# A change to a kernel

A Trainium2 kernel in raw Bass. Each change is traced through the code before it is run; then its result is given, and at the end why.

## The inputs

From the reference program:

~~~python
D_MODEL = 1024
BATCH = 1
SEQ = 128
DEPTH = 2
DEC_BATCH = 1
DEC_SEQ = 512
PAST_LEN = 128
GRID_W = 64
N_BRANCH = 4
BRANCH_W = 256
CONV_W = 3
GQA_HEADS = 4
GQA_KV_HEADS = 2
GQA_GROUP = GQA_HEADS // GQA_KV_HEADS
GQA_HEAD_DIM = 64
RET_HEADS = 4
RET_KEY_DIM = 64
RET_VAL_DIM = 64
RET_CHUNK = 128
DIFF_HEADS = 4
DIFF_HEAD_DIM = 32
Q_BLOCK = 128
ROPE_THETA = 10000.0
EPS = 1e-6
GQA_Q_W = GQA_HEADS * GQA_HEAD_DIM
GQA_KV_W = GQA_KV_HEADS * GQA_HEAD_DIM
RET_QK_W = RET_HEADS * RET_KEY_DIM
RET_V_W = RET_HEADS * RET_VAL_DIM
DIFF_QK_W = DIFF_HEADS * 2 * DIFF_HEAD_DIM
DIFF_V_W = DIFF_HEADS * 2 * DIFF_HEAD_DIM
IN_WIDTHS = (
    BRANCH_W, BRANCH_W, BRANCH_W, BRANCH_W,
    GQA_Q_W, GQA_KV_W, GQA_KV_W, BRANCH_W,
    RET_QK_W, RET_QK_W, RET_V_W, BRANCH_W,
    DIFF_QK_W, DIFF_QK_W, DIFF_V_W, BRANCH_W,
)
IN_W = sum(IN_WIDTHS)
kernel_name = "hybrid_prefix_diffusion_step"
~~~

The reference program's inputs, by name, type and shape:

~~~text
x_prompt: float32 [1, 128, 1024]
x_sample: float32 [1, 512, 1024]
cache_gqa_k: float32 [1, 2, 128, 2, 64]
cache_gqa_v: float32 [1, 2, 128, 2, 64]
cache_diff_k: float32 [1, 2, 128, 4, 2, 32]
cache_diff_v: float32 [1, 2, 128, 4, 64]
state_ret: float32 [1, 2, 2, 4, 64, 64]
c: float32 [1, 1024]
c_ctx: float32 [1024]
w_ada: float32 [2, 1024, 3072]
b_ada: float32 [2, 3072]
norm_gain: float32 [2, 1024]
w_in: float32 [2, 1024, 3840]
conv_w: float32 [2, 3, 256]
gqa_q_gain: float32 [2, 64]
gqa_k_gain: float32 [2, 64]
ret_decay: float32 [2, 2, 4]
diff_lambda: float32 [2, 4, 32]
diff_norm_gain: float32 [2, 64]
w_branch: float32 [2, 4, 256, 1024]
w_mgate: float32 [2, 1024, 4096]
w_out: float32 [2, 1024, 1024]
final_gain: float32 [1024]
~~~

## The kernel

This version passes the check below. Parts that the changes do not touch are left out, as marked.

~~~python
import math
from contextlib import ExitStack
import concourse.bass as bass
import concourse.mybir as mybir
from concourse.alu_op_type import AluOpType as ALU
ACT = mybir.ActivationFunctionType
AX = mybir.AxisListType
F32 = mybir.dt.float32
F32R = mybir.dt.float32r
P = 128
DM = 1024
KT = DM // P
DEPTH = 2
NT = 5
TOK = NT * P
HALF = TOK // 2
GRID_W = 64
RAW = 2
EARLY = 4
CW = 256
WK = KT + 2
EPS = 1e-6
KEYS = 5 * P
CTX_KEYS = 5
O_SCALE = 2.0 ** -30
LAMBDA_INIT = [0.8 - 0.6 * math.exp(-0.3 * l) for l in range(DEPTH)]
A_BG, A_CG, A_IN, A_GATE = 0, 256, 512, 768
B_Q, B_KV, B_GATE = 1024, 1280, 1536
C_Q, C_K, C_V, C_GATE = 1792, 2048, 2304, 2560
D_Q, D_K, D_V, D_GATE = 2816, 3072, 3328, 3584
R_GAIN, R_BADA, R_CONV, R_CTX, R_C, R_END = 0, 16, 64, 76, 84, 92
C_ID, C_ONE, C_RF, C_GF, C_RB, C_GB, C_POS, C_HALF, C_END = 0, 128, 256, 384, 512, 640, 768, 772, 780
ROPE_B, ROPE_D = 4 * 2 * 64, 4 * 2 * 32
class Step:
    def __init__(self, kind, l=0, br="", t=0, h=0, n=0, kt=0, what="", part=0, comps=(), src="", col=0, branch=None,
                 c=0, blk=0, half=0, j=0, pi=0, dest="", b=0, k=0, q=0, of=None):
        self.of = of
        self.kind, self.l, self.br, self.t, self.h, self.n, self.kt = kind, l, br, t, h, n, kt
        self.what, self.part, self.comps, self.src, self.col, self.branch = what, part, comps, src, col, branch
        self.c, self.blk, self.half, self.j, self.pi, self.dest, self.b, self.k, self.q = c, blk, half, j, pi, dest, b, k, q
def spread(main, side):
    out, at = [], 0
    for i, m in enumerate(main):
        out += m
        upto = (i + 1) * len(side) // len(main)
        for s in side[at:upto]:
            out += s
        at = upto
    return out
def staged(rows):
    n = max(g for g, _, _ in rows) + 1
    out = [[] for _ in range(n)]
    for g, _, steps in sorted(rows, key=lambda r: (r[0], r[1])):
        out[g] += steps
    return out
def key_groups(l, br):
    rows = []
    for i, kt in enumerate([0, CTX_KEYS, 1, 2, 3, 4]):
        rows.append((i, 5, [Step("cat", l=l, br=br, what="k", kt=kt)]))
        rows.append((i + 1, 0, [Step("turn", l=l, br=br, what="k", kt=kt)]))
    return staged(rows)
# ... lines 62 to 110 left out
def make_plan():
    plan = []
    n_chunk = [0]
    def chunk(l, src, col, branch=None):
        c = Step("load", l=l, n=n_chunk[0], src=src, col=col, branch=branch)
        n_chunk[0] += 1
        return c
    def pieces(c):
        return [Step("split", l=c.l, n=c.n, part=i, of=c) for i in range(4 if c.branch is None else 5)]
    early = [Step("asplit", l=0, c=c, q=1) for c in range(8)]
    later = [(0, c) for c in range(8, 12)] + [(1, c) for c in range(12)]
    for l in range(DEPTH):
        phases = []
        def tok(src, col, dest):
            c = chunk(l, src, col)
            return c, [[Step("ztok", l=l, n=c.n, t=t, dest=dest)] for t in range(NT)]
        def feat(col, dest):
            c = chunk(l, "w_in", col)
            return c, [[Step("zfeat", l=l, n=c.n, blk=b, half=h, dest=dest)] for b in range(2) for h in range(2)]
        def gates(i, pi, q):
            c = chunk(l, "w_mgate", i * DM + q * CW, branch=i)
            return c, [[Step("gate", l=l, n=c.n, blk=b, half=h),
                        Step("branch", l=l, n=c.n, blk=b, half=h, j=2 * q + b, pi=pi)]
                       for b in range(2) for h in range(2)]
        p1 = [tok("w_in", D_K, "dk"), tok("w_in", D_Q, "dq")]
# ... lines 136 to 147 left out
        def units(ch):
            out = []
            for c, us in ch:
                for k, u in enumerate(us):
                    out += [[("chunk", c, 2, 1)] * (k == 0) + [Step("pass", l=l, n=c.n, q=0, of=u[0])], [Step("pass", l=l, n=c.n, q=1, of=u[0])], u]
            return out
        def pair(two):
            (ck, _), (cq, _) = two
            k, q = units(two[:1]), units(two[1:])
            k[0][0], q[0] = ("chunk", ck, 1, 1), q[0][1:]
            q[9] = [("chunk", cq, 1, 1)] + q[9]
            kt, qt = ([sum(x[3 * t:3 * t + 3], []) for t in range(NT)] for x in (k, q))
            out = [kt[0]]
            for t in range(NT - 1):
                out += [kt[t + 1], qt[t]]
            return out + [qt[NT - 1]]
        body = []
        u = units(p1)
        flat = lambda groups: [s for g in groups for s in g]
        if l == 0:
            for c in range(8):
                body += [early[c]] + [Step("hstat", l=l, t=c - 1)] * (1 <= c < 6) + [Step("xscale", l=l, t=c - 2)] * (2 <= c < 7)
                body += ([Step("adat", l=0, c=c - 1)] if c else []) + [Step("ada", l=0, c=c, of=early[c])]
            body += [Step("adat", l=0, c=7), Step("scales", l=l), p1[0][0], *pieces(p1[0][0]), Step("hturn", l=l, t=0), Step("hturn", l=l, t=1)]
        pr = pair(p1[:2])
        for i, unit in enumerate(pr):
            body += unit
            if i % 2 == 0 and 2 + i // 2 < NT and (l == 0 or 2 + i // 2 >= 3):
                t = 2 + i // 2
                body += [Step("xscale", l=l, t=t + 1)] * (l > 0 and t + 1 < NT) + [Step("hturn", l=l, t=t)]
        body += [Step("decays")] * (l == 0)
        u = units(pa)
        for t in range(1, NT):
            u[2 * t - 1] = u[2 * t - 1] + [Step("vec", l=l, br="D", t=t, part=1)]
        if l == 0:
            for i in range(4 * DEPTH):
                u[8 + 2 * i] = u[8 + 2 * i] + [Step("mask", l=i // 4, h=i % 4)]
# ... lines 185 to 255 left out
    return number(out)
def number(plan):
    n = dict.fromkeys(("big", "big_act", "out", "bk", "tg", "tp", "hturn", "to", "sc", "maps", "exps", "rscore",
                       "adat", "pieces", "raw", "pow", "es", "head", "comb", "cat", "hstat", "ysplit", "msplit", "mod",
                       "qturn", "kdecay", "qdecay", "ada", "asplit", "vec", "bkd"), 0)
    raw_total = [0] * EARLY
    chunk_used = {}
    pieces_of, es_turn, head_to, qslot_sc, last_big = {}, {}, {}, {}, {}
    raws, comb_of, v_tiles = {}, {}, {}
    for s in plan:
        k = s.kind
        s.before = dict(n)
        if k in ("load", "asplit"):
            s.raw = n["raw"]
            s.slot = s.raw % (EARLY if k == "asplit" and s.q == 1 else RAW)
            s.last = raws.get(s.slot)
            raws[s.slot] = s
            raw_total[s.slot] += 32 if k == "load" and s.branch is not None else 16
            s.raw_target = raw_total[s.slot]
            n["raw"] += 1
            if k == "asplit":
                s.a = n["asplit"]
                n["asplit"] += 1
        if k == "split":
            s.rows = (2 * s.part, 2 * s.part + 2)
            s.used = chunk_used.get(s.n - 2)
            n["pieces"] += 1
            s.of.last_piece = s.piece = n["pieces"]
            pieces_of[s.n] = n["pieces"]
        if k == "ada":
            s.a = n["ada"]
            n["ada"] += 1
            assert s.of.a == s.a
        if k in ("ztok", "zfeat", "gate", "out"):
            s.big = n["big"]
            s.bank = s.big % 2
            s.pieces = pieces_of[s.n]
            s.bank_free = last_big.get(s.bank)
            n["big"] += 1
            chunk_used[s.n] = (n["big"], chunk_used.get(s.n, (0, 0))[1])
            if k == "out":
                n["out"] += 1
                last_big[s.bank] = ("out", n["out"])
            else:
# ... lines 300 to 396 left out
        if s.kind in ("oturn", "rout"):
# ... lines 398 to 408 left out
        if s.kind in ("hstat", "ystat"):
# ... lines 410 to 413 left out
def build(nc, t_in, t_out, x_mid, gate_rows):
    plan = make_plan()
    ctx = ExitStack()
    with ctx:
        def sb(name, shape, dt=F32):
            return ctx.enter_context(nc.sbuf_tensor(name, shape, dt))
        def bank(name, cols=512):
            return ctx.enter_context(nc.psum_tensor(name, [P, cols], F32))
        def sem(name):
            return ctx.enter_context(nc.semaphore(name))
        h_hi = sb("h_hi", [P, KT, TOK], F32R)
        h_lo = sb("h_lo", [P, KT, TOK], F32R)
        w_raw = sb("w_raw", [P, RAW, WK, CW])
        w_hi = sb("w_hi", [P, 2, WK, CW], F32R)
        w_lo = sb("w_lo", [P, 2, WK, CW], F32R)
        merged = sb("merged", [P, KT, TOK])
        za = sb("za", [P, NT, 512])
        zv = sb("zv", [P, NT + 1, 256])
        k_stack = sb("k_stack", [P, 8, 6 * P], F32R)
        q_stack = sb("q_stack", [P, 2, 4, P], F32R)
        work = sb("work", [P, 4 * TOK + 2 * TOK + 1024])
        y_hi = sb("y_hi", [P, 2, TOK], F32R)
        y_lo = sb("y_lo", [P, 2, TOK], F32R)
        gy = sb("gy", [P, 2, TOK])
        tg = sb("tg", [P, 2, HALF])
        ra = sb("ra", [P, 512])
        rb = sb("rb", [P, 512])
# ... lines 441 to 445 left out
        rope_b = sb("rope_b", [P, 4, 2, 64])
        rope_d = sb("rope_d", [P, 4, 2, 32])
        cols = sb("cols", [P, R_END])
        cond_w = sb("cond_w", [P, 2 * KT + 32])
        mod = sb("mod", [P, DEPTH, 24, 2])
        gs = sb("gs", [P, KT, 2])
        qk_gain = sb("qk_gain", [P, DEPTH, 2, 64])
        d_gain = sb("d_gain", [P, DEPTH, 64])
        neg_lam = sb("neg_lam", [P, DEPTH])
        lg = sb("lg", [P, DEPTH, 2, 4])
# ... lines 456 to 468 left out
        ident, ones = cst[:, 0:P], cst[:, P:2 * P]
        E, PT, CAT = 0, 4 * TOK, 6 * TOK
        catb = work[:, CAT:CAT + 1024]
        x_res = [za[:, 0:2, :].rearrange("p a b -> p (a b)"), za[:, 2:4, :].rearrange("p a b -> p (a b)"),
                 zv[:, 0:4, :].rearrange("p a b -> p (a b)"), work[:, E:E + 1024],
                 work[:, E + 1024:E + 2048]]
        gate_bc = work[:, PT:PT + 2048].rearrange("p (c n) -> p c n", c=2)
        final_gain = merged[:, 0:2, :].rearrange("p a b -> p (a b)")[:, 0:DM]
        mflat = merged[:, :, :].rearrange("p a b -> p (a b)")
        x_scaled = lambda l, t: mflat[:, (t % 2) * DM:(t % 2 + 1) * DM] if l else x_res[t]
        def raw_slot(i):
            return w_raw[:, i, 0:KT, :] if i < RAW else mflat[:, KT * CW * (i - RAW):KT * CW * (i - RAW + 1)].rearrange("p (k n) -> p k n", k=KT)
        def raw_rows(s):
            a, b = s.rows
            return raw_slot(s.of.slot)[:, a:b, :] if b <= KT else w_raw[:, s.of.slot, a:b, :]
        hf = [mflat[:, 2 * DM:3 * DM], mflat[:, 3 * DM:4 * DM]]
        squares = mflat[:, 4 * DM:5 * DM]
        cond = cond_w[:, 0:2 * KT].rearrange("p (k c) -> p k c", c=2)
# ... lines 487 to 489 left out
        shape_c = work[:, PT:PT + C_HALF - C_RF]
# ... lines 491 to 498 left out
        G = [bank("G0"), bank("G1")]
        BK = bank("BK")
        S = bank("S", 1024)
        TP = bank("TP", 1024)
        TO = bank("TO")
# ... lines 504 to 506 left out
        ada_used = sem("ada_used")
        mask_exp, mask_done = sem("mask_exp"), sem("mask_done")
        params_in, consts_in, cache_in = sem("params_in"), sem("consts_in"), sem("cache_in")
        x_in, xr_in = [sem(f"x_in{t}") for t in range(NT)], sem("xr_in")
        state_in, gain_in = sem("state_in"), sem("gain_in")
        hi_done, lo_done = sem("hi_done"), sem("lo_done")
        big_done, big_evac, out_evac = sem("big_done"), sem("big_evac"), sem("out_evac")
        bk_done, bk_evac, tg_used = sem("bk_done"), sem("bk_evac"), sem("tg_used")
        tp_done, tp_evac, h_half = sem("tp_done"), sem("tp_evac"), sem("h_half")
        to_done, to_evac = sem("to_done"), sem("to_evac")
        sc_done, max_ready, exp_done, sm_done, comb_done = sem("sc_done"), sem("max_ready"), sem("exp_done"), sem("sm_done"), sem("comb_done")
        cat_hi, cat_lo = sem("cat_hi"), sem("cat_lo")
        pow_ask, pow_done = sem("pow_ask"), sem("pow_done")
        sq_done, xs_done = sem("sq_done"), sem("xs_done")
        hh_done, hl_done = sem("hh_done"), sem("hl_done")
        y_ready, yh_done, yl_done = sem("y_ready"), sem("yh_done"), sem("yl_done")
        mh_done, ml_done = sem("mh_done"), sem("ml_done")
        onorm_done = sem("onorm_done")
        kdec_done, qdec_done, scan_done = sem("kdec_done"), sem("qdec_done"), sem("scan_done")
        gate_out, gate_in = sem("gate_out"), sem("gate_in")
        x_added, x_new, stored, cache_out = sem("x_added"), sem("x_new"), [sem(f"stored{t}") for t in range(NT)], sem("cache_out")
        y_stored = sem("y_stored")
        dve_step, act_step = sem("dve_step"), sem("act_step")
        setup_act, setup_dve, setup_pe, mod_done = sem("setup_act"), sem("setup_dve"), sem("setup_pe"), sem("mod_done")
        vec_done = sem("vec_done")
        x_tile = lambda l, t: (x_mid[t * P:(t + 1) * P, :] if l else
                               t_in["x_prompt"][0] if t == 0 else t_in["x_sample"][0, (t - 1) * P:t * P, :])
# ... lines 534 to 545 left out
        def raw_chunk(s):
            w = t_in["w_ada" if s.kind == "asplit" else s.src][s.l]
            col = s.c * CW if s.kind == "asplit" else s.col
            return w[:, col:col + CW].rearrange("(k p) c -> p k c", p=P)
        block = ctx.enter_context(nc.Block())
        @block.sync
        def _(sp):
            sp.dma_start(table[R_CTX:R_C, :], t_in["c_ctx"].rearrange("(r c) -> r c", c=P)).then_inc(tables_in, 16)
            sp.dma_start(table[R_C:R_END, :], t_in["c"].rearrange("b (r c) -> (b r) c", c=P)).then_inc(tables_in, 16)
            sp.dma_start(cst[:, :], t_in["consts"][:, 0:256]).then_inc(tables_in, 16)
            sp.dma_start(table[R_GAIN:R_BADA, :], t_in["norm_gain"].rearrange("l (r c) -> (l r) c", c=P)).then_inc(tables_in, 16)
            sp.dma_start(table[R_BADA:R_CONV, :], t_in["b_ada"].rearrange("l (r c) -> (l r) c", c=P)).then_inc(tables_in, 16)
            sp.dma_start(table[R_CONV:R_CTX, :], t_in["conv_w"].rearrange("l k (r c) -> (l k r) c", c=P)).then_inc(tables_in, 16)
            sp.dma_start(small[:, :], t_in["consts"][:, C_HALF:C_END]).then_inc(small_in, 16)
            for s in plan:
                if s.kind in ("load", "asplit"):
                    if s.last and s.last.kind == "load":
                        sp.wait_ge(lo_done, s.last.last_piece)
                    elif s.last:
                        sp.wait_ge(ada_used, s.last.a + 1)
                    sp.dma_start(raw_slot(s.slot), raw_chunk(s)).then_inc(raw_in[s.slot], 16)
                    if s.kind == "load" and s.branch is not None:
                        q = (s.col % DM)
                        sp.dma_start(w_raw[:, s.slot, KT:WK, :],
                                     t_in["w_branch"][s.l, s.branch][:, q:q + CW].rearrange("(k p) c -> p k c", p=P)
                                     ).then_inc(raw_in[s.slot], 16)
                if s.kind == "ynorm":
                    sp.wait_ge(x_new, 2 * s.t + s.part + 1)
                    half = slice(512 * s.part, 512 * s.part + 512)
                    sp.dma_start(y_tile(s.t)[:, half], x_res[s.t][:, half]).then_inc(y_stored, 16)
            sp.wait_ge(y_stored, 32 * NT)
        @block.gpsimd
        def _(pool):
            for t in range(2):
                pool.dma_start(x_res[t], x_tile(0, t)).then_inc(x_in[t], 16)
            for t in range(2, NT):
                pool.dma_start(x_res[t], x_tile(0, t)).then_inc(x_in[t], 16)
            pool.wait_ge(small_in, 16)
            for s in plan:
                if s.kind == "hstat":
                    if s.t == 0:
                        if s.l > 0:
                            pool.wait_ge(to_done, s.before["to"])
                        pool.dma_start(kc[:, :], t_in["cache_diff_k"][0, s.l].rearrange("t h c d -> t (h c d)")).then_inc(cache_in, 16)
                        pool.dma_start(zv[:, NT, :], t_in["cache_diff_v"][0, s.l].rearrange("t h d -> t (h d)")).then_inc(cache_in, 16)
                if s.kind == "ztok" and s.t == 0:
                    if s.dest in ("dk", "dv"):
# ... lines 593 to 597 left out
                    if s.dest == "bkv":
                        pool.wait_ge(to_done, s.before["to"])
                        pool.wait_ge(cat_lo, s.before["cat"])
                        pool.dma_start(kc[:, 0:P], t_in["cache_gqa_k"][0, s.l].rearrange("t h d -> t (h d)")).then_inc(cache_in, 16)
                        pool.dma_start(zv[:, NT, 0:P], t_in["cache_gqa_v"][0, s.l].rearrange("t h d -> t (h d)")).then_inc(cache_in, 16)
                        pool.wait_ge(big_evac, s.before["big_act"] + 1)
                        pool.dma_start(t_out["gqa_v"][0, s.l].rearrange("t h d -> t (h d)"), zv[:, 0, 0:P]).then_inc(cache_out, 16)
                    if s.dest == "ck":
                        pool.wait_ge(tp_done, s.before["tp"])
                        for d, (c, p0) in enumerate([(0, 0), (3, 64)]):
                            pool.dma_start(states[p0:p0 + 64, c, :, :], t_in["state_ret"][0, s.l, d].rearrange("h k v -> k h v")).then_inc(state_in, 16)
                if s.kind == "vec" and s.br == "B":
                    if s.part == 0:
# ... lines 611 to 669 left out
        def cat_source(s):
            if s.what == "k":
                return kc[:, :] if s.kt == 0 else za[:, 0 if s.kt == CTX_KEYS else s.kt, 256:512]
            return za[:, s.t, 128 * s.part:128 * s.part + 128] if s.br == "D" else za[:, s.t, 0:256]
        def cat_tile(s):
            return s.t if s.what == "q" else 0 if s.kt == CTX_KEYS else s.kt
        def e_slot(i):
            return work[:, E + (i % 4) * TOK:E + (i % 4 + 1) * TOK]
        def p_slot(i):
            return work[:, PT + (i % 2) * TOK:PT + (i % 2 + 1) * TOK]
        def y_source(br):
            return merged[:, 2:4, :] if br == "A" else gy[:, :, :]
        A_SLOT = {"bg": 0, "cg": 2, "in": 4, "agate": 6}
        @block.scalar
        def _(act):
            steps = [0]
            def after(ins):
                steps[0] += 1
                ins.then_inc(act_step, 1)
                act.wait_ge(act_step, steps[0])
            act.wait_ge(cols_ready, 1)
            nc.scalar.activation(tanh_c, cols[:, R_CTX:R_END], ACT.Tanh, scale=0.5).then_inc(tanh_done, 1)
            act.dma_start(shape_c, t_in["consts"][:, C_RF:C_HALF]).then_inc(consts_in, 16)
            act.dma_start(lg[:, :, :, :].rearrange("p l a h -> p (l a h)"),
                          t_in["ret_decay"].rearrange("l a h -> (l a h)").partition_broadcast(P)).then_inc(params_in, 16)
            act.dma_start(rb[:, 0:256], t_in["diff_lambda"].rearrange("l a d -> (l a d)").partition_broadcast(P)).then_inc(params_in, 16)
            act.dma_start(qk_gain[:, :, 0, :], t_in["gqa_q_gain"].partition_broadcast(P)).then_inc(params_in, 16)
            act.dma_start(qk_gain[:, :, 1, :], t_in["gqa_k_gain"].partition_broadcast(P)).then_inc(params_in, 16)
            act.dma_start(d_gain[:, :, :], t_in["diff_norm_gain"].partition_broadcast(P)).then_inc(params_in, 16)
            act.dma_start(rope_b[:, :, :, :], t_in["rope_b"].rearrange("p (t a n) -> p t a n", t=4, a=2)).then_inc(consts_in, 16)
            act.dma_start(rope_d[:, :, :, :], t_in["rope_d"].rearrange("p (t a n) -> p t a n", t=4, a=2)).then_inc(consts_in, 16)
            for s in plan:
                k = s.kind
                if k == "decays":
                    act.wait_ge(setup_dve, 1)
                    after(nc.scalar.activation(ra[:, 0:16], ra[:, 0:16], ACT.Exp, scale=-1.0))
                    nc.scalar.activation(ra[:, 16:32], ra[:, 0:16], ACT.Ln, bias=1.0).then_inc(setup_act, 1)
                    nc.scalar.activation(e_sum[:, 0:4], msq[:, 0:4], ACT.Exp).then_inc(setup_act, 1)
                elif k == "mask":
# ... lines 709 to 717 left out
                    for d in range(2):
                        nc.scalar.activation(decay[:, P * (2 * (i % 2) + d):P * (2 * (i % 2) + d + 1)],
                                             rel[:, 2 * d, :], ACT.Exp, scale=lg[:, s.l, d, s.h:s.h + 1]).then_inc(mask_exp, 1)
                if k == "split":
                    act.wait_ge(raw_in[s.of.slot], s.of.raw_target)
                    if s.n >= 2:
                        for done, count in zip((big_done, bk_done), s.used):
                            if count:
                                act.wait_ge(done, count)
                    a, b = s.rows
                    nc.scalar.activation(w_hi[:, s.n % 2, a:b, :], raw_rows(s), ACT.Copy).then_inc(hi_done, 1)
                elif k == "hstat":
                    if s.l == 0:
                        act.wait_ge(x_in[s.t], 16)
                        if s.t:
                            act.wait_ge(sq_done, s.t)
                        nc.scalar.activation(squares, x_res[s.t], ACT.Square, accum_out=ssum[:, s.t:s.t + 1]).then_inc(sq_done, 1)
                elif k == "out":
                    act.wait_ge(x_added, s.before["out"] + 1)
                    act.wait_ge(ml_done, NT * (s.l + 1))
                    act.wait_ge(sq_done, NT + s.before["out"])
                    nc.scalar.activation(squares[:, 0:CW], x_res[s.t][:, s.q * CW:(s.q + 1) * CW], ACT.Square,
                                         accum_out=qsum[:, s.t, s.q:s.q + 1]).then_inc(sq_done, 1)
                elif k == "hturn":
                    act.wait_ge(mod_done, s.l + 1)
                    act.wait_ge(tp_done, s.tp + 1)
                    done = s.l * NT + s.t
                    if done >= 2:
                        act.wait_ge(hl_done, done - 1)
                    if s.l > 0:
                        act.wait_ge(ml_done, NT * s.l)
                    c = 0 if s.t == 0 else 1
                    for kt in range(4):
                        ins = nc.scalar.activation(hf[s.t % 2][:, kt * P:(kt + 1) * P], TP[:, kt * P:(kt + 1) * P], ACT.Identity,
                                                   scale=gs[:, kt, c:c + 1], bias=mod[:, s.l, kt, c:c + 1])
                    ins.then_inc(tp_evac, 1)
                    act.wait_ge(tp_evac, s.tp + 1)
                    act.wait_ge(h_half, done + 1)
                    if s.big0:
                        act.wait_ge(big_done, s.big0)
                    nc.scalar.activation(h_hi[:, :, s.t * P:(s.t + 1) * P], hf[s.t % 2].rearrange("p (k n) -> p k n", k=KT),
                                         ACT.Copy).then_inc(hh_done, 1)
                elif k in ("ztok", "zfeat", "gate"):
                    g = G[s.bank]
# ... lines 762 to 857 left out
        def _(dve):
            steps = [0]
            def after(*ins):
                for i in ins:
                    i.then_inc(dve_step, 1)
                steps[0] += len(ins)
                dve.wait_ge(dve_step, steps[0])
            V = nc.vector
            def ask_rstd(s, src, m, width, scratch, eps=EPS):
                after(V.tensor_tensor(scratch, src, src, ALU.mult))
                dve.wait_ge(pow_done, s.pow - 1)
                after(V.tensor_reduce(msq[:, 0:m], scratch, AX.X, ALU.add))
                V.tensor_scalar(st[:, 0:m], msq[:, 0:m], 1.0 / width, eps, ALU.mult, ALU.add).then_inc(pow_ask, 1)
# ... lines 871 to 881 left out
            for s in plan:
                k = s.kind
                if k == "decays":
# ... lines 885 to 895 left out
                    for l in range(DEPTH):
                        after(V.tensor_scalar(neg_lam[:, l:l + 1], e_sum[:, 2 * l + 1:2 * l + 2], LAMBDA_INIT[l], None, ALU.subtract))
                        after(V.tensor_tensor(neg_lam[:, l:l + 1], neg_lam[:, l:l + 1], e_sum[:, 2 * l:2 * l + 1], ALU.subtract))
                    V.tensor_tensor(lgf, lgf, ra[:, 16:32], ALU.subtract).then_inc(setup_dve, 1)
                    dve.wait_ge(setup_dve, 2)
                elif k == "mask":
# ... lines 902 to 904 left out
                    after(V.tensor_tensor(f, f, rel[:, 1, :], ALU.mult), V.tensor_tensor(b, b, rel[:, 3, :], ALU.mult))
                    V.tensor_tensor(mask[:, s.l, s.h, :], f, b, ALU.add).then_inc(mask_done, 1)
                if k == "split":
                    a, b = s.rows
                    dve.wait_ge(hi_done, s.piece)
                    V.tensor_tensor(w_lo[:, s.n % 2, a:b, :], raw_rows(s), w_hi[:, s.n % 2, a:b, :].bitcast(F32), ALU.subtract).then_inc(lo_done, 1)
                if k == "ada":
                    dve.wait_ge(ada_used, s.a + 1)
                    dve.wait_ge(to_done, s.before["to"])
                    V.tensor_copy(ada_rows[:, :], BK[:, 0:CW]).then_inc(bk_evac, 1)
                elif k == "adat":
                    dve.wait_ge(to_done, s.to + 1)
                    b0 = R_BADA + 24 * s.l + 2 * s.c
                    m = mod[:, s.l, 2 * s.c:2 * s.c + 2, :]
                    after(V.tensor_reduce(m, TO[:, 0:2 * P].rearrange("p (b j r) -> p b r j", b=2, j=4)[:, :, 0:2, :], AX.X, ALU.add))
                    V.tensor_tensor(m, m, cols[:, b0:b0 + 2].unsqueeze(2).broadcast_to([P, 2, 2]), ALU.add).then_inc(to_evac, 1)
                elif k == "scales":
                    dve.wait_ge(to_evac, s.before["to"])
                    if s.l == 0:
                        dve.wait_ge(ada_used, s.before["ada"])
                    if s.l > 0:
                        dve.wait_ge(hh_done, NT * s.l)
                    V.scalar_tensor_tensor(out=gs[:, :, :], in0=mod[:, s.l, KT:2 * KT, :], scalar=1.0,
                                           in1=cols[:, R_GAIN + KT * s.l:R_GAIN + KT * (s.l + 1)].unsqueeze(2).broadcast_to([P, KT, 2]),
                                           op0=ALU.add, op1=ALU.mult).then_inc(mod_done, 1)
                elif k == "hstat":
                    dve.wait_ge(pow_done, s.pow - 1)
                    if s.l == 0:
                        dve.wait_ge(sq_done, s.t + 1)
                    else:
                        dve.wait_ge(sq_done, 4 * NT * s.l + s.t + 1)
                        after(V.tensor_reduce(ssum[:, s.t:s.t + 1], qsum[:, s.t, :], AX.X, ALU.add))
                    V.tensor_scalar(st[:, s.t:s.t + 1], ssum[:, s.t:s.t + 1], 1.0 / DM, EPS, ALU.mult, ALU.add).then_inc(pow_ask, 1)
                elif k == "xscale":
                    dve.wait_ge(pow_done, s.pow)
                    if s.l > 0 and s.xs_free:
                        dve.wait_ge(tp_done, s.xs_free)
                    if s.l > 0:
                        dve.wait_ge(ml_done, NT * s.l)
                        dve.wait_ge(mh_done, NT * s.l)
                    V.tensor_scalar(x_scaled(s.l, s.t), x_res[s.t], rs[:, s.t:s.t + 1], None, ALU.mult).then_inc(xs_done, 1)
                elif k == "hturn":
                    dve.wait_ge(tp_done, s.tp + 1)
                    dve.wait_ge(mod_done, s.l + 1)
                    done = s.l * NT + s.t
                    if done >= 2:
                        dve.wait_ge(hh_done, done - 1)
                        dve.wait_ge(hl_done, done - 1)
                    c = 0 if s.t == 0 else 1
                    for kt in range(4, KT):
                        ins = V.tensor_scalar(hf[s.t % 2][:, kt * P:(kt + 1) * P], TP[:, kt * P:(kt + 1) * P], gs[:, kt, c:c + 1],
                                              mod[:, s.l, kt, c:c + 1], ALU.mult, ALU.add)
                    ins.then_inc(h_half, 1)
                    dve.wait_ge(hh_done, done + 1)
                    V.tensor_tensor(h_lo[:, :, s.t * P:(s.t + 1) * P], hf[s.t % 2].rearrange("p (k n) -> p k n", k=KT),
                                    h_hi[:, :, s.t * P:(s.t + 1) * P].bitcast(F32), ALU.subtract).then_inc(hl_done, 1)
                elif k == "zfeat" and s.dest in ("gate", "agate"):
                    half = slice(s.half * HALF, (s.half + 1) * HALF)
# ... lines 963 to 1157 left out
                elif k == "ystat":
                    dve.wait_ge(pow_done, s.pow - 1)
                    dve.wait_ge(sq_done, 4 * NT * DEPTH + s.t + 1)
                    after(V.tensor_reduce(ssum[:, s.t:s.t + 1], qsum[:, s.t, :], AX.X, ALU.add))
                    V.tensor_scalar(st[:, s.t:s.t + 1], ssum[:, s.t:s.t + 1], 1.0 / DM, EPS, ALU.mult, ALU.add).then_inc(pow_ask, 1)
                elif k == "ynorm":
                    dve.wait_ge(pow_done, s.pow)
# ... lines 1165 to 1169 left out
        def _(pe):
            mm = nc.tensor.matmul
            def tp_free(s):
                if s.tp:
                    pe.wait_ge(tp_evac, s.tp)
                if s.tp_h:
                    pe.wait_ge(h_half, s.tp_h)
            pe.wait_ge(tables_in, 16 * 6)
            nc.tensor.transpose(TP[:, 0:R_END], table[0:R_END, :], ident[0:R_END, 0:R_END]).then_inc(setup_pe, 1)
            pe.wait_ge(cond_ready, 1)
            for s in plan:
                k = s.kind
                if k in ("pass", "ztok", "zfeat", "gate", "out"):
                    i = s.q if k == "pass" else 2
                    if k == "pass":
                        s = s.of
                        k = "main"
                    if i == 0 and s.bank_free:
                        pe.wait_ge(big_evac if s.bank_free[0] == "act" else out_evac, s.bank_free[1])
                    if s.kind == "ztok" and s.dest in ("dk", "dq"):
                        pe.wait_ge(hl_done, NT * s.l + s.t + 1)
                    elif s.kind == "out":
                        pe.wait_ge(ml_done, NT * s.l + s.t + 1)
                    else:
                        pe.wait_ge(hl_done, NT * (s.l + 1))
                    w = s.n % 2
                    pe.wait_ge(hi_done, s.pieces)
                    token = s.kind in ("ztok", "out")
                    g = G[s.bank]
                    if token:
                        t = slice(s.t * P, (s.t + 1) * P)
                        order = [(h_hi, w_hi), (h_lo, w_hi), (h_hi, w_lo)]
                    else:
                        half = slice(s.half * HALF, (s.half + 1) * HALF)
                        c = slice(s.blk * P, (s.blk + 1) * P)
                        order = [(w_hi, h_hi), (w_hi, h_lo), (w_lo, h_hi)]
                    a, b = order[i]
                    if i == 2:
                        pe.wait_ge(lo_done, s.pieces)
                    for kt in range(KT):
                        first, last = i == 0 and kt == 0, i == 2 and kt == KT - 1
                        if token:
                            ins = mm(g[:, 0:CW], a[:, kt, t], b[:, w, kt, :], start=first, stop=last)
                        else:
                            ins = mm(g[:, 0:HALF], a[:, w, kt, c], b[:, kt, half], start=first, stop=last)
                    if i == 2:
                        ins.then_inc(big_done, 1)
                if k == "branch":
# ... lines 1218 to 1229 left out
                if k == "ada":
                    if s.bk_evac:
                        pe.wait_ge(bk_evac, s.bk_evac)
                    if s.bk_tg:
                        pe.wait_ge(tg_used, s.bk_tg)
                    pe.wait_ge(raw_in[s.of.slot], s.of.raw_target)
                    raw = raw_slot(s.of.slot)
                    for kt in range(KT):
                        r = 32 * (kt % 4)
                        ins = mm(BK[r:r + 32, 0:CW], cond_w[:, 2 * kt:2 * kt + 32], raw[:, kt, :], start=kt < 4, stop=kt >= 4, tile_position=(0, r))
                    ins.then_inc(ada_used, 1)
                elif k == "adat":
                    if s.to:
# ... lines 1243 to 1245 left out
                        ins = nc.tensor.transpose(TO[:, b * P:(b + 1) * P], ada_rows[:, b * P:(b + 1) * P], ident)
                    ins.then_inc(to_done, 1)
                elif k == "hturn":
                    tp_free(s)
                    pe.wait_ge(xs_done, s.l * NT + s.t + 1)
                    for kt in range(KT):
                        ins = nc.tensor.transpose(TP[:, kt * P:(kt + 1) * P], x_scaled(s.l, s.t)[:, kt * P:(kt + 1) * P], ident)
                    ins.then_inc(tp_done, 1)
                elif k == "turn":
                    tp_free(s)
                    pe.wait_ge(cat_lo, s.cat)
                    for i in range(8 if (s.what, s.br) == ("k", "D") else 4):
                        ins = nc.tensor.transpose(TP[:, i * P:(i + 1) * P], catb[:, i * P:(i + 1) * P], ident)
                    ins.then_inc(tp_done, 1)
                elif k == "map":
                    if s.sc_exp:
                        pe.wait_ge(exp_done, s.sc_exp)
                    if s.sc_sm:
                        pe.wait_ge(sm_done, s.sc_sm)
                    pe.wait_ge(tp_evac, s.q_need)
                    for i, comp in enumerate(s.comps):
                        if s.t == 0:
# ... lines 1268 to 1343 left out
INS = ["x_prompt", "x_sample", "cache_gqa_k", "cache_gqa_v", "cache_diff_k", "cache_diff_v", "state_ret", "c", "c_ctx",
       "w_ada", "b_ada", "norm_gain", "w_in", "conv_w", "gqa_q_gain", "gqa_k_gain", "ret_decay", "diff_lambda",
       "diff_norm_gain", "w_branch", "w_mgate", "w_out", "final_gain"]
OUTS = [("y_prompt", (1, P, DM)), ("y_sample", (1, 4 * P, DM)), ("gqa_k", (1, DEPTH, P, 2, 64)), ("gqa_v", (1, DEPTH, P, 2, 64)),
# ... lines 1348 to 1368 left out
def kernel(**inputs):
# ... lines 1370 to 1375 left out
    t_in = {n: nc.dram_tensor("in_" + n, a.shape, F32, kind="ExternalInput").ap() for n, a in arrays.items()}
    t_out = {n: nc.dram_tensor("out_" + n, shape, F32, kind="ExternalOutput").ap() for n, shape in OUTS}
    x_mid = nc.dram_tensor("x_mid", (NT * P, DM), F32, kind="Internal").ap()
    gate_rows = nc.dram_tensor("gate_rows", (DEPTH, 2, DM), F32, kind="Internal").ap()
# ... lines 1380 to 1383 left out
~~~

## The check

Each version is built for the chip and then run in the instruction-level simulator with its race detector on. The run must end, and the outputs must be finite and agree with the reference within bounds. A version can fail by a data race, a semaphore race, a deadlock, NaN or inf, wrong values, a read of memory that it has not written, or a refusal by the build. The simulator fills memory that was never written with NaN and refuses most reads of bytes that still belong to an earlier tile.

## Change 1, to the kernel above

~~~diff
--- before.py
+++ after.py
@@ -117,7 +117,8 @@
         return c
     def pieces(c):
         return [Step("split", l=c.l, n=c.n, part=i, of=c) for i in range(4 if c.branch is None else 5)]
-    early = [Step("asplit", l=0, c=c, q=1) for c in range(8)]
+    order = [0, 4, 1, 5, 2, 6, 3, 7]
+    early = [Step("asplit", l=0, c=c, q=1) for c in order]
     later = [(0, c) for c in range(8, 12)] + [(1, c) for c in range(12)]
     for l in range(DEPTH):
         phases = []
@@ -165,16 +166,24 @@
         u = units(p1)
         flat = lambda groups: [s for g in groups for s in g]
         if l == 0:
-            for c in range(8):
-                body += [early[c]] + [Step("hstat", l=l, t=c - 1)] * (1 <= c < 6) + [Step("xscale", l=l, t=c - 2)] * (2 <= c < 7)
-                body += ([Step("adat", l=0, c=c - 1)] if c else []) + [Step("ada", l=0, c=c, of=early[c])]
-            body += [Step("adat", l=0, c=7), Step("scales", l=l), p1[0][0], *pieces(p1[0][0]), Step("hturn", l=l, t=0), Step("hturn", l=l, t=1)]
+            def quarter(j):
+                return [Step("adat", l=0, c=order[2 * j + 1]), Step("scales", l=0, part=j), Step("hquarter", l=0, part=j)]
+            for i, c in enumerate(order):
+                body += [early[i]] + [Step("hstat", l=0, t=i - 1)] * (i in (1, 2)) + [Step("xscale", l=0, t=i - 2)] * (i in (2, 3))
+                body += [Step("hturn", l=0, t=0)] * (i == 3)
+                if i % 2:
+                    body += [Step("adat", l=0, c=order[i - 1])]
+                elif i:
+                    body += quarter(i // 2 - 1)
+                body += [Step("ada", l=0, c=c, of=early[i])] + [Step("xfirst", l=0, t=i - 3)] * (i >= 5)
+            body += quarter(3) + [p1[0][0], *pieces(p1[0][0]), Step("hturn", l=0, t=1), Step("hstat", l=0, t=2), Step("xscale", l=0, t=2)]
         pr = pair(p1[:2])
         for i, unit in enumerate(pr):
             body += unit
             if i % 2 == 0 and 2 + i // 2 < NT and (l == 0 or 2 + i // 2 >= 3):
                 t = 2 + i // 2
                 body += [Step("xscale", l=l, t=t + 1)] * (l > 0 and t + 1 < NT) + [Step("hturn", l=l, t=t)]
+                body += [Step("hstat", l=l, t=t + 1), Step("xscale", l=l, t=t + 1)] * (l == 0 and t + 1 < NT)
         body += [Step("decays")] * (l == 0)
         u = units(pa)
         for t in range(1, NT):
@@ -259,7 +268,7 @@
                        "adat", "pieces", "raw", "pow", "es", "head", "comb", "cat", "hstat", "ysplit", "msplit", "mod",
                        "qturn", "kdecay", "qdecay", "ada", "asplit", "vec", "bkd"), 0)
     raw_total = [0] * EARLY
-    chunk_used = {}
+    chunk_used, first_piece = {}, {}
     pieces_of, es_turn, head_to, qslot_sc, last_big = {}, {}, {}, {}, {}
     raws, comb_of, v_tiles = {}, {}, {}
     for s in plan:
@@ -281,6 +290,8 @@
             s.used = chunk_used.get(s.n - 2)
             n["pieces"] += 1
             s.of.last_piece = s.piece = n["pieces"]
+            if s.part == 0:
+                first_piece[s.n] = n["pieces"] - 1
             pieces_of[s.n] = n["pieces"]
         if k == "ada":
             s.a = n["ada"]
@@ -290,6 +301,7 @@
             s.big = n["big"]
             s.bank = s.big % 2
             s.pieces = pieces_of[s.n]
+            s.piece0 = first_piece[s.n] if s.n not in chunk_used else None
             s.bank_free = last_big.get(s.bank)
             n["big"] += 1
             chunk_used[s.n] = (n["big"], chunk_used.get(s.n, (0, 0))[1])
@@ -429,7 +441,9 @@
         merged = sb("merged", [P, KT, TOK])
         za = sb("za", [P, NT, 512])
         zv = sb("zv", [P, NT + 1, 256])
+        k_at = nc.sbuf_base
         k_stack = sb("k_stack", [P, 8, 6 * P], F32R)
+        early_raw = nc.alloc_sbuf_tensor_at("early_raw", [P, EARLY - RAW, KT, CW], F32, offset=k_at)
         q_stack = sb("q_stack", [P, 2, 4, P], F32R)
         work = sb("work", [P, 4 * TOK + 2 * TOK + 1024])
         y_hi = sb("y_hi", [P, 2, TOK], F32R)
@@ -477,7 +491,7 @@
         mflat = merged[:, :, :].rearrange("p a b -> p (a b)")
         x_scaled = lambda l, t: mflat[:, (t % 2) * DM:(t % 2 + 1) * DM] if l else x_res[t]
         def raw_slot(i):
-            return w_raw[:, i, 0:KT, :] if i < RAW else mflat[:, KT * CW * (i - RAW):KT * CW * (i - RAW + 1)].rearrange("p (k n) -> p k n", k=KT)
+            return w_raw[:, i, 0:KT, :] if i < RAW else early_raw[:, i - RAW, :, :]
         def raw_rows(s):
             a, b = s.rows
             return raw_slot(s.of.slot)[:, a:b, :] if b <= KT else w_raw[:, s.of.slot, a:b, :]
@@ -519,6 +533,7 @@
         pow_ask, pow_done = sem("pow_ask"), sem("pow_done")
         sq_done, xs_done = sem("sq_done"), sem("xs_done")
         hh_done, hl_done = sem("hh_done"), sem("hl_done")
+        hq_act, hq_dve, hq_hi = sem("hq_act"), sem("hq_dve"), sem("hq_hi")
         y_ready, yh_done, yl_done = sem("y_ready"), sem("yh_done"), sem("yl_done")
         mh_done, ml_done = sem("mh_done"), sem("ml_done")
         onorm_done = sem("onorm_done")
@@ -569,6 +584,16 @@
                         sp.dma_start(w_raw[:, s.slot, KT:WK, :],
                                      t_in["w_branch"][s.l, s.branch][:, q:q + CW].rearrange("(k p) c -> p k c", p=P)
                                      ).then_inc(raw_in[s.slot], 16)
+                    if s.kind == "load" and s.n == 1:
+                        sp.dma_start(shape_c, t_in["consts"][:, C_RF:C_HALF]).then_inc(consts_in, 16)
+                        sp.dma_start(lg[:, :, :, :].rearrange("p l a h -> p (l a h)"),
+                                      t_in["ret_decay"].rearrange("l a h -> (l a h)").partition_broadcast(P)).then_inc(params_in, 16)
+                        sp.dma_start(rb[:, 0:256], t_in["diff_lambda"].rearrange("l a d -> (l a d)").partition_broadcast(P)).then_inc(params_in, 16)
+                        sp.dma_start(qk_gain[:, :, 0, :], t_in["gqa_q_gain"].partition_broadcast(P)).then_inc(params_in, 16)
+                        sp.dma_start(qk_gain[:, :, 1, :], t_in["gqa_k_gain"].partition_broadcast(P)).then_inc(params_in, 16)
+                        sp.dma_start(d_gain[:, :, :], t_in["diff_norm_gain"].partition_broadcast(P)).then_inc(params_in, 16)
+                        sp.dma_start(rope_b[:, :, :, :], t_in["rope_b"].rearrange("p (t a n) -> p t a n", t=4, a=2)).then_inc(consts_in, 16)
+                        sp.dma_start(rope_d[:, :, :, :], t_in["rope_d"].rearrange("p (t a n) -> p t a n", t=4, a=2)).then_inc(consts_in, 16)
                 if s.kind == "ynorm":
                     sp.wait_ge(x_new, 2 * s.t + s.part + 1)
                     half = slice(512 * s.part, 512 * s.part + 512)
@@ -578,12 +603,13 @@
         def _(pool):
             for t in range(2):
                 pool.dma_start(x_res[t], x_tile(0, t)).then_inc(x_in[t], 16)
-            for t in range(2, NT):
-                pool.dma_start(x_res[t], x_tile(0, t)).then_inc(x_in[t], 16)
             pool.wait_ge(small_in, 16)
             for s in plan:
+                if s.kind == "xfirst":
+                    pool.wait_ge(ada_used, s.before["ada"])
+                    pool.dma_start(x_res[s.t], x_tile(0, s.t)).then_inc(x_in[s.t], 16)
                 if s.kind == "hstat":
-                    if s.t == 0:
+                    if s.t == (0 if s.l else 2):
                         if s.l > 0:
                             pool.wait_ge(to_done, s.before["to"])
                         pool.dma_start(kc[:, :], t_in["cache_diff_k"][0, s.l].rearrange("t h c d -> t (h c d)")).then_inc(cache_in, 16)
@@ -689,15 +715,6 @@
                 act.wait_ge(act_step, steps[0])
             act.wait_ge(cols_ready, 1)
             nc.scalar.activation(tanh_c, cols[:, R_CTX:R_END], ACT.Tanh, scale=0.5).then_inc(tanh_done, 1)
-            act.dma_start(shape_c, t_in["consts"][:, C_RF:C_HALF]).then_inc(consts_in, 16)
-            act.dma_start(lg[:, :, :, :].rearrange("p l a h -> p (l a h)"),
-                          t_in["ret_decay"].rearrange("l a h -> (l a h)").partition_broadcast(P)).then_inc(params_in, 16)
-            act.dma_start(rb[:, 0:256], t_in["diff_lambda"].rearrange("l a d -> (l a d)").partition_broadcast(P)).then_inc(params_in, 16)
-            act.dma_start(qk_gain[:, :, 0, :], t_in["gqa_q_gain"].partition_broadcast(P)).then_inc(params_in, 16)
-            act.dma_start(qk_gain[:, :, 1, :], t_in["gqa_k_gain"].partition_broadcast(P)).then_inc(params_in, 16)
-            act.dma_start(d_gain[:, :, :], t_in["diff_norm_gain"].partition_broadcast(P)).then_inc(params_in, 16)
-            act.dma_start(rope_b[:, :, :, :], t_in["rope_b"].rearrange("p (t a n) -> p t a n", t=4, a=2)).then_inc(consts_in, 16)
-            act.dma_start(rope_d[:, :, :, :], t_in["rope_d"].rearrange("p (t a n) -> p t a n", t=4, a=2)).then_inc(consts_in, 16)
             for s in plan:
                 k = s.kind
                 if k == "decays":
@@ -738,8 +755,21 @@
                     act.wait_ge(sq_done, NT + s.before["out"])
                     nc.scalar.activation(squares[:, 0:CW], x_res[s.t][:, s.q * CW:(s.q + 1) * CW], ACT.Square,
                                          accum_out=qsum[:, s.t, s.q:s.q + 1]).then_inc(sq_done, 1)
-                elif k == "hturn":
-                    act.wait_ge(mod_done, s.l + 1)
+                elif k == "hquarter":
+                    j = s.part
+                    act.wait_ge(mod_done, j + 1)
+                    nc.scalar.activation(hf[0][:, 2 * j * P:(2 * j + 1) * P], TP[:, 2 * j * P:(2 * j + 1) * P], ACT.Identity,
+                                         scale=gs[:, 2 * j, 0:1], bias=mod[:, 0, 2 * j, 0:1]).then_inc(tp_evac if j == 3 else hq_act, 1)
+                    if j == 3:
+                        act.wait_ge(tp_evac, 1)
+                        act.wait_ge(h_half, 1)
+                    else:
+                        act.wait_ge(hq_act, j + 1)
+                        act.wait_ge(hq_dve, j + 1)
+                    nc.scalar.activation(h_hi[:, 2 * j:2 * j + 2, 0:P], hf[0][:, 2 * j * P:(2 * j + 2) * P].rearrange("p (k n) -> p k n", k=2),
+                                         ACT.Copy).then_inc(hh_done if j == 3 else hq_hi, 1)
+                elif k == "hturn" and (s.l, s.t) != (0, 0):
+                    act.wait_ge(mod_done, s.l + 4)
                     act.wait_ge(tp_done, s.tp + 1)
                     done = s.l * NT + s.t
                     if done >= 2:
@@ -920,12 +950,11 @@
                     V.tensor_tensor(m, m, cols[:, b0:b0 + 2].unsqueeze(2).broadcast_to([P, 2, 2]), ALU.add).then_inc(to_evac, 1)
                 elif k == "scales":
                     dve.wait_ge(to_evac, s.before["to"])
-                    if s.l == 0:
-                        dve.wait_ge(ada_used, s.before["ada"])
                     if s.l > 0:
                         dve.wait_ge(hh_done, NT * s.l)
-                    V.scalar_tensor_tensor(out=gs[:, :, :], in0=mod[:, s.l, KT:2 * KT, :], scalar=1.0,
-                                           in1=cols[:, R_GAIN + KT * s.l:R_GAIN + KT * (s.l + 1)].unsqueeze(2).broadcast_to([P, KT, 2]),
+                    a, b = (0, KT) if s.l else (2 * s.part, 2 * s.part + 2)
+                    V.scalar_tensor_tensor(out=gs[:, a:b, :], in0=mod[:, s.l, KT + a:KT + b, :], scalar=1.0,
+                                           in1=cols[:, R_GAIN + KT * s.l + a:R_GAIN + KT * s.l + b].unsqueeze(2).broadcast_to([P, b - a, 2]),
                                            op0=ALU.add, op1=ALU.mult).then_inc(mod_done, 1)
                 elif k == "hstat":
                     dve.wait_ge(pow_done, s.pow - 1)
@@ -943,9 +972,24 @@
                         dve.wait_ge(ml_done, NT * s.l)
                         dve.wait_ge(mh_done, NT * s.l)
                     V.tensor_scalar(x_scaled(s.l, s.t), x_res[s.t], rs[:, s.t:s.t + 1], None, ALU.mult).then_inc(xs_done, 1)
-                elif k == "hturn":
+                elif k == "hquarter":
+                    j = s.part
+                    if j == 0:
+                        dve.wait_ge(tp_done, 1)
+                    dve.wait_ge(mod_done, j + 1)
+                    V.tensor_scalar(hf[0][:, (2 * j + 1) * P:(2 * j + 2) * P], TP[:, (2 * j + 1) * P:(2 * j + 2) * P], gs[:, 2 * j + 1, 0:1],
+                                    mod[:, 0, 2 * j + 1, 0:1], ALU.mult, ALU.add).then_inc(h_half if j == 3 else hq_dve, 1)
+                    if j == 3:
+                        dve.wait_ge(hh_done, 1)
+                    else:
+                        dve.wait_ge(hq_hi, j + 1)
+                    ins = V.tensor_tensor(h_lo[:, 2 * j:2 * j + 2, 0:P], hf[0][:, 2 * j * P:(2 * j + 2) * P].rearrange("p (k n) -> p k n", k=2),
+                                          h_hi[:, 2 * j:2 * j + 2, 0:P].bitcast(F32), ALU.subtract)
+                    ins.then_inc(hl_done if j == 3 else dve_step, 1)
+                    steps[0] += j < 3
+                elif k == "hturn" and (s.l, s.t) != (0, 0):
                     dve.wait_ge(tp_done, s.tp + 1)
-                    dve.wait_ge(mod_done, s.l + 1)
+                    dve.wait_ge(mod_done, s.l + 4)
                     done = s.l * NT + s.t
                     if done >= 2:
                         dve.wait_ge(hh_done, done - 1)
@@ -1187,13 +1231,13 @@
                     if i == 0 and s.bank_free:
                         pe.wait_ge(big_evac if s.bank_free[0] == "act" else out_evac, s.bank_free[1])
                     if s.kind == "ztok" and s.dest in ("dk", "dq"):
-                        pe.wait_ge(hl_done, NT * s.l + s.t + 1)
+                        pe.wait_ge(hl_done if i else hh_done, NT * s.l + s.t + 1)
                     elif s.kind == "out":
-                        pe.wait_ge(ml_done, NT * s.l + s.t + 1)
+                        pe.wait_ge(ml_done if i else mh_done, NT * s.l + s.t + 1)
                     else:
                         pe.wait_ge(hl_done, NT * (s.l + 1))
+                    pe.wait_ge(hi_done, s.pieces if s.piece0 is None or i else s.piece0 + 1)
                     w = s.n % 2
-                    pe.wait_ge(hi_done, s.pieces)
                     token = s.kind in ("ztok", "out")
                     g = G[s.bank]
                     if token:
@@ -1205,9 +1249,11 @@
                         order = [(w_hi, h_hi), (w_hi, h_lo), (w_lo, h_hi)]
                     a, b = order[i]
                     if i == 2:
-                        pe.wait_ge(lo_done, s.pieces)
+                        pe.wait_ge(lo_done, s.pieces if s.piece0 is None else s.piece0 + 1)
                     for kt in range(KT):
                         first, last = i == 0 and kt == 0, i == 2 and kt == KT - 1
+                        if s.piece0 is not None and kt in (2, 4, 6) and i != 1:
+                            pe.wait_ge(lo_done if i else hi_done, s.piece0 + kt // 2 + 1)
                         if token:
                             ins = mm(g[:, 0:CW], a[:, kt, t], b[:, w, kt, :], start=first, stop=last)
                         else:
~~~

### Trace

1. Diff, in order.
   - `make_plan`: chunk order becomes `[0,4,1,5,2,6,3,7]`. `quarter(j)` adds adat, scales and hquarter. `hturn` t=0 moves to i==3, and `xfirst` is new.
   - The l=0 pair loop gains hstat/xscale for t=3 and 4.
   - `number`: adds `first_piece` and `piece0`.
   - SBUF: `early_raw` overlays `k_stack`, and `raw_slot` 2 and 3 move there from `mflat`.
   - New semaphores: `hq_act`, `hq_dve`, `hq_hi`.
   - sync: eight parameter DMAs arrive from the scalar queue, after load n==1.
   - gpsimd: x tiles 2..4 wait for `ada_used`; the cache DMAs for l=0 go at t==2.
   - scalar and vector: `hquarter` branches. `hturn` skips (0,0) and waits `mod_done` of l+4. `scales` handles two blocks at a time and drops its `ada_used` wait.
   - tensor: pass 0 waits `hh_done`/`mh_done`, and weight waits go piece by piece.

2. Chunk order against the data each quarter needs. `adat` writes `mod[:, l, 2c:2c+2]`. Quarter j needs shift blocks 2j, 2j+1 (chunk j) and scale blocks 8+2j, 9+2j (chunk 4+j). `order[2j]` = j and `order[2j+1]` = 4+j. Quarter 0 uses chunks 0 and 4, quarter 1 chunks 1 and 5, quarter 3 chunks 3 and 7. `scales` takes `gs[:, 2j:2j+2]` with matching gain columns. The indices agree.

3. The plan, unrolled.
   - i=0: asplit, ada(0).
   - i=1: asplit, hstat 0, adat(0), ada(4).
   - i=2: asplit, hstat 1, xscale 0, then `quarter(0)` = adat(4), scales 0, hquarter 0, then ada(1).
   - i=3: asplit, xscale 1, `hturn` t=0, adat(1), ada(5).
   - i=4: quarter(1), ada(2).
   - End: quarter(3), load, pieces, hturn 1, hstat 2, xscale 2.
   
   So hquarter 0 stands before the `hturn` t=0 that fills TP.

4. Can that order hang? Vector at hquarter 0 waits `dve.wait_ge(tp_done, 1)`. Tensor must pass adat(4), ada(1), then hturn 0. Vector copied ada(4) out of BK before this point, so `bk_evac` is already 2. ada(1) needs only its raw DMA. hturn 0 needs `xs_done` 1, which comes from xscale 0, before hquarter 0 on vector. Its `tp_free` has no earlier TP step to count. Tensor needs ada(1)'s copy only at adat(1), after hturn 0. `tp_done` therefore reaches 1 and nothing hangs here.

5. Does scalar have the same protection at hquarter 0? Its lines are `act.wait_ge(mod_done, j + 1)` and then an activation reading `TP[:, 2 * j * P:(2 * j + 1) * P]`, which is TP[:, 0:128]. No `tp_done` wait stands before it. Could `mod_done` 1 carry the order?
   - The increment comes from scales 0 on vector, which waits `to_evac` for the two adat steps. Those follow tensor's transposes of chunks 0 and 4.
   - On tensor, chunk 4's transposes come at i=2, before ada(1) and before hturn 0.
   - Vector's `tp_done` wait comes after scales 0, and the `hq_dve` wait on scalar comes after the TP read.
   - Scalar's earlier steps, hstat 0 and hstat 1, wait only on `x_in` and `sq_done`.
   
   No edge leads from the TP write to this read. After `mod_done` 1, scalar may read at once, while tensor still waits for the third chunk's DMA before ada(1) and hturn 0.

6. Does an edge run the other way, from the read to the write? hturn 0 waits `xs_done` 1 and a raw DMA count through ada(1). Neither depends on scalar's activation. Write and read of TP[:, 0:128] are unordered in both directions. They share a bank and its quadrants; the Trainium skill's PSUM page says that a TensorE write and a ScalarE read of one bank and quadrant at once raise a collision. Even without overlap, the read would take the setup transpose's columns 0..91 and, beyond them, columns that no printed line has written by then.

7. The later quarters on scalar. Quarter 1 waits `mod_done` 2, which needs `to_evac` for adat(1). On tensor, adat(1) follows hturn 0's transposes, and matmuls complete in program order by the TensorE page. So that read is ordered. Quarters 2 and 3 follow likewise. Only j=0 is exposed.

8. Handshakes inside a quarter. The vector subtraction reads `hf` after `hq_hi` j+1. Scalar signals that after `hq_dve` j+1 and its own `hq_act` j+1, so both halves are complete. At j=3 the same path uses `tp_evac`, `h_half` and `hh_done`. `steps[0] += j < 3` matches the three `dve_step` increments, so later `after` calls count correctly. Closed.

9. `mod_done` values: four at l=0, a fifth at l=1. `s.l + 4` gives 4 and 5, as required.

10. `early_raw` takes 2×8×256×4 = 16384 bytes of `k_stack`'s 8×768×4 = 24576, so it stays inside. Slots 2 and 3 are last read by `ada`. Every later printed `hturn` branch on scalar and vector waits `mod_done` 4 or 5, which follows the last adat of the eight early chunks and so the last early ada on tensor. Key stacking comes after projections made from those. The old slot 3 overlapped `hf`; the new place removes that overlap.

11. Weight pieces. For the first chunk `piece0` = 0: pass 0 waits hi 1, then 2, 3, 4 at kt 2, 4, 6. Pass 2 does the same on `lo_done`. Pass 1 waits for all pieces. `hh_done` covers `h_hi` in pass 0, and `hl_done` covers `h_lo` in pass 1. These close.

12. Late x loads. `xfirst` t=2, 3, 4 follow ada at i=5, 6, 7, and each `hstat` waits `x_in[t]`. The parameter DMAs precede their consumers' semaphore counts on a queue that has no wait on `decays`. No hang appears.

13. Ranking. The missing order at scalar's hquarter 0 exists on every schedule, since no chain from `tp_done` reaches it. It sits at the very start of the run, before any output. Stale or unwritten values in `h_hi` would be its consequence. The forecast is a race on TP between tensor's hturn 0 transposes and scalar's first quarter read, with a NaN or unwritten-read report as the lesser alternative.

Verdict before the run: it fails with a data race (chance of passing: 5 in 100).

### Result

The version read memory that it had not written, or went out of bounds.

~~~text
RuntimeError: Attempt to read data for psum tensor TP (id: 5) accessed memory that's partially uninitialized
~~~

## Trying a fix

Steps 5 and 6 found it: scalar's `hquarter` 0 reads `TP[:, 0:128]` with no `tp_done` wait. Only the setup transpose's 92 columns (`R_END`) are written then, hence "partially uninitialized" on `TP`. The repair adds vector's missing counterpart on scalar.

~~~diff
--- before.py
+++ after.py
@@ -758,4 +758,6 @@
                 elif k == "hquarter":
                     j = s.part
+                    if j == 0:
+                        act.wait_ge(tp_done, 1)
                     act.wait_ge(mod_done, j + 1)
                     nc.scalar.activation(hf[0][:, 2 * j * P:(2 * j + 1) * P], TP[:, 2 * j * P:(2 * j + 1) * P], ACT.Identity,
~~~

`tp_done` 1 comes from the last transpose of `hturn` 0, so all 1024 columns of TP are written before scalar's first quarter read, and later quarters inherit the wait. It cannot hang: `hturn` 0 needs `xscale` 0 and the third chunk, and scalar's square for `hstat` 0 stands earlier. The remaining risk is a second fault hidden so far, in the moved x and parameter loads, the `early_raw` overlay or left-out counters; it looks moderate. Chance of passing: 82 in 100.

The patched version failed with a data race.

~~~text
PsumBankConflict: PSUM bank conflict (core 0): DVE READ(TP) and the earlier Activation READ(TP) both use PSUM bank 5, partitions 0-31, and nothing orders them: the earlier instruction is Activation instruction #4 and engine DVE is only synchronized with Activation instructions through #3. Two engines may not access one 2048-byte PSUM bank within the same 32-partition quadrant at the same time, reads included and whether or not their bytes overlap (here partitions 0-127 on Activation and 0-127 on DVE): the bank is one single-ported RAM per partition and the hardware does not arbitrate. On trn2 the NEFF runs to completion and NRT reports TRAINIUM_NC_ERROR_TYPE_PSUM_COLLISION (NRT_EXEC_COMPLETED_WITH_ERR, code 1004), a colliding read can return corrupted data and a colliding Activation or DVE write is mostly dropped; measured for every pairing of a PE write, an Activation read or write and a DVE read or write in one block, clean across quadrants and across banks. Order the two with a semaphore wait, or put them on different banks. (neuron-cc's scheduler fences such pairs, in a pass conc
~~~

### A second try, on top of the first

The first fault is gone; the bank conflict that it hid now shows, before the cut end of the message. Activation #4 is scalar's first `hquarter` read, after tanh and two squares, of `TP[:, 0:128]`; vector reads `TP[:, 128:256]`. A bank holds 512 columns, so quarters 0 and 1 share one, quarters 2 and 3 the next. Vector waits only `tp_done` and `mod_done` before its read, the order known through #3. `hturn` avoids this by giving each engine its own 512 columns; the diff's interleaved blocks lost that. The next quarter's scalar read is already behind `hq_dve`, so only scalar-before-vector within each quarter is missing. Vector must wait `hq_act` j+1, or `tp_evac` 1 at j=3, covering all four. A scalar wait on `hq_dve`, or `h_half` 1 at j=3, before its read would order them too, needing moved lines.

~~~diff
--- before.py
+++ after.py
@@ -980,4 +980,5 @@
                         dve.wait_ge(tp_done, 1)
                     dve.wait_ge(mod_done, j + 1)
+                    dve.wait_ge(tp_evac if j == 3 else hq_act, 1 if j == 3 else j + 1)
                     V.tensor_scalar(hf[0][:, (2 * j + 1) * P:(2 * j + 2) * P], TP[:, (2 * j + 1) * P:(2 * j + 2) * P], gs[:, 2 * j + 1, 0:1],
                                     mod[:, 0, 2 * j + 1, 0:1], ALU.mult, ALU.add).then_inc(h_half if j == 3 else hq_dve, 1)
~~~

Each vector quarter read now follows scalar's, and scalar's next read follows `hq_dve`, so every pair in a TP bank is ordered. Scalar signals before it waits for vector, so no cycle arises. The counts fit: `hq_act` rises once per quarter 0 to 2, and `tp_evac` 1 comes at j=3, before `hturn` 1 can add to it. What remains is a fault hidden later, in the overlay, moved loads or left-out lines; a pass is the likelier outcome. Chance of passing: 84 in 100.

The patched version passed the check.

The runs confirm both faults: each wait removed its message, and the last version passes; it was not run on a chip. The patches cure them. The bank order is needed for these column ranges, and it gives up the overlap of scalar's and vector's TP reads within a quarter, since vector now starts after scalar's read has completed. No printed line shows another place to mend.

## Why change 1 failed

The deciding rule, that never-written memory may as a rule not be read, comes from the check's text. Before the change, scalar's `hturn` waited `act.wait_ge(tp_done, s.tp + 1)`, which `hquarter` did not copy. On a chip the read could take old PSUM contents into `h_hi`, or meet tensor's write. The second rule, from the Trainium skill's PSUM page, is that two engines may not use one bank and quadrant at once, reads included; colliding reads mostly return wrong data.

The trace in hindsight. Steps 5 and 6 found the right access, but step 13 ranked it as a race and left the unwritten read as "the lesser alternative". Step 6 already had the deciding number, columns 0..91 written, and step 5 had tensor still to pass `ada` of the third chunk and its DMA wait. Scalar reading ahead of the fill was the likely order, and the check stops at such a read.

Step 7 concluded "Only j=0 is exposed" from the fill alone, and step 8 closed the handshakes inside a quarter without checking banks. With 128 fp32 columns per block and 512 per bank, blocks 2j and 2j+1 share a bank in all four quarters. Both engines were released by the same `mod_done` value, and nothing ordered their two reads. The first run stopped before this fault could show, and the second reported it.

The patched version keeps the blocks where they are and puts vector's read behind scalar's. Giving each engine a bank of its own, as `hturn` does, would keep the two reads free to overlap, but the transposes would then have to write the blocks of `hturn` t=0 to other columns.

To carry over. When a step is split and moved ahead of the step that fills its PSUM source, check on each reading engine separately that its read is ordered after the fill, by a wait on the fill or through a chain of other waits, and compare the columns already written with those read. When two engines share the split work, map each one's columns to banks for every part, and look for an order between any two accesses in the same bank and quadrant.
